# A change to a kernel

A Trainium2 kernel in raw Bass. Each change is traced through the code before it is run; then its result is given, and at the end why.

## The inputs

From the reference program:

~~~python
D_MODEL = 1024
BATCH = 1
SEQ = 512
DEPTH = 2
DEC_BATCH = 8
DEC_SEQ = 1
PAST_LEN = 256
PAGE_SIZE = 128
N_EVEN = (DEPTH + 1) // 2
N_ODD = DEPTH // 2
D_MIX = D_MODEL
H_A = 4
DV_A = D_MIX // 2 // H_A
DK_A = DV_A // 2
GLA_RANK = 16
GLA_TAU = 16.0
H_B = 4
DK_B = D_MIX // 2 // H_B
DV_B = DK_B
CONV_W = 4
H_C = 8
HD_C = D_MIX // 2 // H_C
D_RNN = D_MIX // 2
H_D = 8
BD_D = D_RNN // H_D
RG_C = 8.0
D_FF = ((8 * D_MODEL // 3 + 255) // 256) * 256
CHUNK = 64
Q_BLOCK = 128
EPS = 1e-6
EVEN_SIZES = (H_A * DK_A, H_A * DK_A, H_A * DV_A, H_A * DV_A, GLA_RANK, 3 * H_B * DK_B, H_B * DV_B, H_B, H_B)
ODD_SIZES = (H_C * HD_C, H_C * HD_C, H_C * HD_C, D_RNN, D_RNN)
D_IN_EVEN = sum(EVEN_SIZES)
D_IN_ODD = sum(ODD_SIZES)
kernel_name = 'hybrid_gla_gdn_stickbreak_rglru_macaron_step'
~~~

The reference program's inputs, by name, type and shape:

~~~text
x_prompt: float32 [1, 512, 1024]
x_sample: float32 [8, 1, 1024]
state_gla: float32 [1, 8, 4, 64, 128]
state_gdn: float32 [1, 8, 4, 128, 128]
state_gdn_conv: float32 [1, 8, 3, 1536]
cache_sb_k: float32 [1, 20, 128, 8, 64]
cache_sb_v: float32 [1, 20, 128, 8, 64]
state_rg_h: float32 [1, 8, 512]
state_rg_conv: float32 [1, 8, 3, 512]
page_table: int32 [8, 2]
ln_ffn: float32 [2, 2, 1024]
ffn_w_gate: float32 [2, 2, 1024, 2816]
ffn_w_up: float32 [2, 2, 1024, 2816]
ffn_w_down: float32 [2, 2, 2816, 1024]
ln_mix_e: float32 [1, 1024]
w_in_e: float32 [1, 1024, 3608]
gla_w_gate: float32 [1, 16, 256]
gla_b_gate: float32 [1, 256]
gla_onorm: float32 [1, 128]
gdn_conv_w: float32 [1, 4, 1536]
gdn_a_log: float32 [1, 4]
gdn_dt_bias: float32 [1, 4]
gdn_onorm: float32 [1, 128]
w_out_e: float32 [1, 1024, 1024]
ln_mix_o: float32 [1, 1024]
w_in_o: float32 [1, 1024, 2560]
sb_bias: float32 [1, 8]
rg_conv_w: float32 [1, 4, 512]
rg_conv_b: float32 [1, 512]
rg_w_a: float32 [1, 8, 64, 64]
rg_b_a: float32 [1, 512]
rg_w_x: float32 [1, 8, 64, 64]
rg_b_x: float32 [1, 512]
rg_lambda: float32 [1, 512]
w_out_o: float32 [1, 1024, 1024]
ln_final: float32 [1024]
~~~

## The kernel

This version passes the check below. Parts that the changes do not touch are left out, as marked.

~~~python
from contextlib import ExitStack
import concourse.bass as bass
from concourse import mybir
F32 = mybir.dt.float32
F32R = mybir.dt.float32r
BF16 = mybir.dt.bfloat16
I32 = mybir.dt.int32
ACT = mybir.ActivationFunctionType
ALU = mybir.AluOpType
AX = mybir.AxisListType
P = 128
EPS = 1e-6
# ... lines 13 to 20 left out
LN_EXP = "natural_log_exp_and_others"
STAGES = [("ffn", 0), ("mix_e", 0), ("ffn", 1), ("ffn", 2), ("mix_o", 0), ("ffn", 3)]
# ... lines 23 to 28 left out
def build_step(nc, i, o):
    TP = i["x_prompt"].shape[1]
    TS = i["x_sample"].shape[0]
    TOK = TP + TS
    HALF = TOK // 2
    DM = i["x_prompt"].shape[2]
    FF = i["ffn_w_gate"].shape[3]
    KD, KF = DM // P, FF // P
    NB = TP // P
    LAYERS = i["ln_ffn"].shape[0]
    HB = i["gdn_a_log"].shape[1]
    HA = i["state_gla"].shape[2]
# ... lines 41 to 43 left out
    HC = i["sb_bias"].shape[1]
    HDC = i["cache_sb_k"].shape[4]
    PAGES = i["page_table"].shape[1]
# ... lines 47 to 52 left out
    TAIL = CW - 1 + TS
    assert TOK % 4 == 0 and DM % P == 0 and FF % P == 0 and TP % P == 0 and KF % 2 == 0 and KD % 4 == 0
# ... lines 55 to 65 left out
    LAST_NORM = len(STAGES)
# ... lines 67 to 82 left out
    XW = DM // XG
# ... lines 84 to 112 left out
    with ctx:
        def sb(name, shape, dt=F32, stack=ctx):
            return stack.enter_context(nc.sbuf_tensor(name, shape, dt))
        def sem(name):
            return ctx.enter_context(nc.semaphore(name))
        ident = sb("ident", [P, P])
        ones = sb("ones", [P, P])
# ... lines 120 to 136 left out
        def banks(n, m):
            return PS[:, n:n + m, :].rearrange("p a b -> p (a b)")
# ... lines 139 to 150 left out
        xrow = sb("xrow", [P, NB, DM], F32, st)
        xsrow = sb("xsrow", [TS, DM], F32, st)
# ... lines 153 to 160 left out
        yrow = sb("yrow", [P, NB, DM], F32, st)
        ysrow = sb("ysrow", [TS, DM], F32, st)
# ... lines 163 to 225 left out
        OX, OY, OQ, OK, OV = 0, KR, 2 * KR, 2 * KR + KC, 2 * KR + 2 * KC
# ... lines 227 to 234 left out
        after = sb("after", [P, P], F32, st)
# ... lines 236 to 285 left out
        qaR = sb("qaR", [HA * TS, DV], F32, sample_at)
        sample_at.close()
        def slot_of(n):
            return tmp[:].rearrange("p a b -> p (a b)")[:, n * HB * P:(n + 1) * HB * P]
        def kd(c):
            return heads4(slot_of(c))
        qdA = slot_of(0).rearrange("p (r c) -> p r c", r=HP * TS)
        EG = heads4(slot_of(1))
        def L21(c):
            return tmp[0:C].rearrange("p a b -> p (a b)")[:, 2 * TOK + 16 + c * HB * C:2 * TOK + 16 + (c + 1) * HB * C]\
                .rearrange("p (h t) -> p h t", h=HB)
        def DTf(c):
            return heads4(cutB[:, c, 0:2].rearrange("p l h s -> p (l h s)"))
        def kb(c):
            return heads4(cutB[:, c, 2:4].rearrange("p l h s -> p (l h s)"))
        def vb(c):
            return heads4(X[:, c].rearrange("p l h s -> p (l h s)"))
        tails = cutB[0:TAIL, 2:4].rearrange("p c l h s -> p (c l h s)")[:, 0:QKV * P]
        rel0 = heads4(rstd[:, 0:TP])
        vn = rel0
        sqG, rnG = tmp[:, 0, :], tmp[:, 1, :]
        sqC, rnC = (T1[:, n:n + 2].rearrange("p c h s -> p (c h s)") for n in (0, 2))
        stB2 = relB
        x_loaded = [sem(f"x_loaded{n}") for n in range(XG)]
        p_loaded, s_loaded, x_turned = sem("p_loaded"), sem("s_loaded"), sem("x_turned")
        consts = sem("consts")
        setup_t, prm_ready = sem("setup_t"), sem("prm_ready")
        w_loaded = [sem(f"w_loaded{n}") for n in range(STAGE_SLOTS)]
        hi_ready, lo_ready, unit_done = sem("hi_ready"), sem("lo_ready"), sem("unit_done")
        x_ready, sq_ready, ssum_zero, ssum_added = sem("x_ready"), sem("sq_ready"), sem("ssum_zero"), sem("ssum_added")
        norm_sum, ln_ready, rstd_ready = sem("norm_sum"), sem("ln_ready"), sem("rstd_ready")
# ... lines 317 to 323 stand in the diff
        small_part = sem("small_part")
        pe_read, conv_step, silu_e = sem("pr_read_e"), sem("conv_step_e"), sem("silu_e")
        dve_chain, act_chain = sem("dve_chain"), sem("act_chain")
        gla_z, gla_sp, gla_r, gdn_sp, gates = (sem(n) for n in ("gla_z", "gla_sp", "gla_r", "gdn_sp", "gates"))
        hn_sq, hn_sum, hn_rn, hn_done = sem("hn_sq"), sem("hn_sum"), sem("hn_rn"), sem("hn_done")
        tail_row, tail_stored, e_stored = sem("tail_row"), sem("tail_stored"), sem("e_stored")
        col_t, col_ready = sem("col_t"), sem("col_ready")
        (ga_exp, ga_dif, ga_fac, ga_fac2, ga_att, ga_attc, ga_mask, ga_vt, ga_vtc, ga_kdt, ga_kdtc, ga_o, ga_oc,
         ga_s, ga_sc) = (sem("ga_" + n) for n in
            "exp dif fac fac2 att attc mask vt vtc kdt kdtc o oc s sc".split())
        (gb_in, gb_mask, gb_eg, gb_rel, gb_c1, gb_out, gb_qg, gb_dt0, gb_d0, gb_d0c, gb_t1, gb_t1c, gb_dd, gb_ddc, gb_zero,
         gb_kv, gb_kd, gb_kb, gb_w, gb_wc, gb_uc, gb_ws, gb_vn, gb_s, gb_sc, gb_o, gb_oc) = (
            sem("gb_" + n) for n in ("in mask eg rel c1 out qg dt0 d0 d0c t1 t1c dd ddc zero kv kd kb w wc uc ws vn s "
                                     "sc o oc").split())
        (sa_bc, sa_eg, sa_zero, sa_diag, sa_ks, sa_ksc, sa_kst, sa_qk, sa_vn, sa_r, sa_rc, sa_b, sa_kv, sa_st, sa_o) = (
            sem("sa_" + n) for n in "bc eg zero diag ks ksc kst qk vn r rc b kv st o".split())
        o_hi, o_lo = sem("o_hi"), sem("o_lo")
        o_loaded, o_stored = sem("o_loaded"), sem("o_stored")
        o_consts, CONSTS = consts, 3
        OWN = CONSTS + 12 + PAGES * TS
        po_read, conv_step_o, xo_ready = sem("pr_read_o"), sem("conv_step_o"), sem("xo_ready")
        rg_c1, rg_c2, rg_z, rg_sig, rg_u, rg_a, rg_m, rg_mult, rg_gelu, rg_od = (
            sem("rg_" + n) for n in "c1 c2 z sig u a m mult gelu od".split())
        kv_t, row_t = sem("kv_t"), sem("row_t")
        v_rows = sem("v_rows")
        k_rows = sem("k_rows")
        sk_z, sk_read, sk_ln, sk_sp, sk_acc, sk_sub, sk_w, sk_o, sk_oc = (
            sem("sk_" + n) for n in "z read ln sp acc sub w o oc".split())
        page_loaded = [sem(f"page_loaded{n}") for n in range(4)]
        q_saved, q_loaded = sem("q_saved"), [sem(f"q_loaded{n}") for n in range(2)]
        sm_kq, sm_ln, sm_w, sm_pv = (sem("sm_" + n) for n in "kq ln w pv".split())
        sm_step = sem("sm_step")
        sm_sum = sem("sm_sum")
# ... lines 357 to 362 left out
        def _(sp):
            def unit_free(u):
                sp.wait_ge(hi_ready, u - STAGE_SLOTS + 1)
                sp.wait_ge(lo_ready, u - STAGE_SLOTS + 1)
            def load(s, src, tiles=UNIT):
                slot = s % STAGE_SLOTS
                dst = stage[:, slot, 0:tiles * P].rearrange("p (k n) -> p k n", n=P)
                sp.dma_start(dst, src).then_inc(w_loaded[slot], 16)
            def tiled(w):
                return w.rearrange("(k p) n -> p k n", p=P)
            def small_rows():
                for dst, group, first in ((prow_a, ROWS_A, NF), (prow_b, ROWS_B, NA)):
                    for name, n in group:
                        r = PRM[name] - first
                        sp.dma_start(dst[r:r + n, :], rows(i[name])).then_inc(p_loaded, 16)
                sp.dma_start(hrow_g[:], i["state_gdn_conv"][0].rearrange("b w n -> (b w) n")).then_inc(s_loaded, 16)
                sp.dma_start(hrow_r[:], i["state_rg_conv"][0].rearrange("b w n -> (b w) n")).then_inc(s_loaded, 16)
                sp.dma_start(hrow_0[:], i["state_rg_h"][0]).then_inc(s_loaded, 16)
            def ffn_in(f):
# ... lines 382 to 392 left out
                loop(sp, 1 if f == 0 else 0, KF // 2, body)
            def ffn_down(f):
# ... lines 395 to 402 left out
                loop(sp, 0, KD // 4, body)
            def tiles4(b, w, column, first, last):
                def body(t):
                    for q in range(4):
                        unit_free(b + 4 * t + q)
                        load(b + q, w[:, :, bass.ds((4 * (t - first) + q) * P + column, P)])
                loop(sp, first, last, body)
            def mix_e():
                b, w = FIRST["mix_e0"], tiled(i["w_in_e"][0])
                qk, v = HA * DKA, HA * DV
                la = 2 * qk + 2 * v
                qkv = la + RANK
                ab = qkv + (QKV + HB) * P
                unit_free(b)
                slot = b % STAGE_SLOTS
                dst = stage[:, slot, :].rearrange("p (k n) -> p k n", n=P)
                sp.dma_start(dst[:, :, 0:RANK], w[:, :, la:la + RANK]).then_inc(small_part, 16)
                sp.dma_start(dst[:, :, 32:32 + HB], w[:, :, ab:ab + HB]).then_inc(small_part, 16)
                sp.wait_ge(small_part, 32)
                sp.dma_start(dst[:, :, 64:64 + HB], w[:, :, ab + HB:ab + 2 * HB]).then_inc(w_loaded[slot], 16)
                tiles4(b + 1, w, qkv, 0, 3)
                tiles4(b + 1, w, 0, 3, 6)
                tiles4(b + 1, w, qkv + QKV * P, 6, 7)
            for name, f in STAGES:
                if name == "ffn":
                    ffn_in(f)
                    ffn_down(f)
                elif name == "mix_e":
                    mix_e()
                    tiles4(FIRST["out_e0"], tiled(i["w_out_e"][0]), 0, 0, KD // 4)
                elif name == "mix_o":
                    b, w = FIRST["mix_o0"], tiled(i["w_in_o"][0])
# ... lines 435 to 452 stand in the diff
                    pool.affine_select(out=m, in_=m, compare_op=op, fill=0.0, base=base, pattern=pattern,
                                       channel_multiplier=mult).then_inc(e_consts, 1)
                    select.n += 1
                pool.wait_ge(unit_done, FIRST["mix_e0"])
                pool.dma_start(stB_s[:].rearrange("p b h v -> p (b h) v"),
                               i["state_gdn"][0].rearrange("b h k v -> k (b h) v")).then_inc(e_loaded, 16)
                pool.dma_start(wgate[:], i["gla_w_gate"][0]).then_inc(e_loaded, 16)
                pool.dma_start(gdnp[32:32 + HB, 0:1], i["gdn_dt_bias"].rearrange("a h -> h a")).then_inc(e_loaded, 16)
                pool.dma_start(gdnp[32:32 + HB, 1:2], i["gdn_a_log"].rearrange("a h -> h a")).then_inc(e_loaded, 16)
                pool.memset(masks[:], 0.0).then_inc(e_consts, 1)
                pool.memset(stA[:], 0.0).then_inc(e_consts, 1)
                pool.memset(stB[:], 0.0).then_inc(e_consts, 1)
                pool.wait_ge(e_consts, 3)
                for l in range(6):
                    half = masks[:, l, :].rearrange("p (n a b) -> p n a b", a=2, b=1 << l)
                    pool.memset(half[:, :, 1, :], 1.0).then_inc(e_consts, 1)
                select.n = 9
                select(masks[:, 0, :].rearrange("p (n a) -> p n a", a=2)[:, :, 1], ALU.is_equal, 0, [[-2, P // 2]], 1)
                for l in range(1, 6):
                    b = 1 << l
                    half = masks[:, l, :].rearrange("p (n a b) -> p n a b", a=2, b=b)[:, :, 1, :]
                    select(half, ALU.is_ge, 0, [[-2 * b, P // (2 * b)], [0, b]], 1)
                    select(half, ALU.is_ge, b - 1, [[2 * b, P // (2 * b)], [0, b]], -1)
                for c in range(NB):
                    pool.wait_ge(ga_attc, c + 1)
                    a = attT[:].rearrange("p a b t -> p (a b) t")
                    pool.affine_select(out=a, in_=a, compare_op=ALU.is_ge, fill=0.0, base=0,
                                       pattern=[[0, HA], [1, P]], channel_multiplier=-1).then_inc(ga_mask, 1)
                pool.wait_ge(sa_eg, 1)
                pool.wait_ge(ga_att, NB)
                pool.memset(kqd[:], 0.0).then_inc(sa_zero, 1)
                def save(dst, src):
                    pool.dma_start(dst, src).then_inc(e_stored, 16)
                pool.wait_ge(ga_sc, NB)
                pool.wait_ge(ga_oc, NB)
                for par in range(2):
                    src = i["state_gla"][0].rearrange("b (h q) k v -> q k (b h) v", q=2)[par]
                    pool.dma_start(stA_s[par * DKA:(par + 1) * DKA, :, :, :].rearrange("p b h v -> p (b h) v"), src)\
# ... lines 491 to 498 left out
                for c in range(NB):
                    pool.wait_ge(gb_out, 3 * c + 1)
                    pool.affine_select(out=qk_rel(c), in_=qk_rel(c), compare_op=ALU.is_ge, fill=0.0, base=0,
                                       pattern=[[0, HB], [1, P]], channel_multiplier=-1).then_inc(gb_mask, 1)
# ... lines 503 to 514 left out
            def mix_o():
# ... lines 516 to 520 left out
                pool.tensor_copy(ident16[:], ident[:]).then_inc(o_consts, 1)
# ... lines 522 to 524 left out
                for n, w in enumerate(("rg_w_a", "rg_w_x")):
                    for q in range(2):
                        src = i[w][0].rearrange("(m q) a b -> q a m b", q=2)[q]
                        half = slice(q * (P // 2), (q + 1) * (P // 2))
                        pool.dma_start(wrg[half, n, :, half], src).then_inc(o_loaded, 16)
                pool.affine_select(out=after[:], in_=after[:], compare_op=ALU.is_gt, fill=0.0, base=0,
                                   pattern=[[-1, P]], channel_multiplier=1).then_inc(o_consts, 1)
                pool.affine_select(out=upto[:], in_=upto[:], compare_op=ALU.is_ge, fill=0.0, base=0,
                                   pattern=[[-1, P]], channel_multiplier=1).then_inc(o_consts, 1)
                pool.affine_select(out=hide[:], in_=hide[:], compare_op=ALU.is_gt, fill=-FAR, base=0,
                                   pattern=[[1, P]], channel_multiplier=-1).then_inc(o_consts, 1)
                def load_q(b):
                    pool.dma_start(qrow[:, b % 2, :], q_rows[b:b + 1, :].to_broadcast([P, WC])).then_inc(q_loaded[b % 2], 16)
                def load_pages(g):
                    cache = i["cache_sb_v" if g >= TS else "cache_sb_k"]
                    for p in range(PAGES):
                        at = g % TS * PAGES + p
                        page = nc.values_load(ptab[0:1, at:at + 1], engines=[mybir.EngineType.Pool], min_val=0,
                                              max_val=POOL - 1,
                                              skip_runtime_bounds_check_because="the table names pages of the pool")
                        late = g >= TS + 4
                        pool.dma_start(late_pages[g % 4][:, p, :] if late else pages[:, g % 4, p, :],
                                       cache[0, bass.ds(page, 1)].rearrange("a t h d -> t (a h d)"))\
                            .then_inc((late_loaded if late else page_loaded)[g % 4], 16)
                def save(dst, src):
                    pool.dma_start(dst, src).then_inc(o_stored, 16)
                pool.wait_ge(o_loaded, 96)
                pool.wait_ge(rg_od, KR)
                pool.wait_ge(v_rows, 1)
                pool.dma_start(q_rows, rowS[:, 0, :]).then_inc(q_saved, 16)
                load_pages(0)
                load_pages(1)
                pool.wait_ge(q_saved, 16)
                load_q(0)
                load_q(1)
                load_pages(2)
                load_pages(3)
                pool.memset(smW[:], 0.0).then_inc(o_consts, 1)
                pool.memset(own[:], 0.0).then_inc(o_consts, 1)
                pool.memset(of_sample[:], 1.0).then_inc(o_consts, 1)
                pool.wait_ge(o_consts, CONSTS + 11)
                save(o["rgc_s"][0, :, 0:CW - 2, :], i["state_rg_conv"][0, :, 1:CW - 1, :])
                for n in range(TS):
                    pool.wait_ge(sm_kq, n + 1)
# ... lines 569 to 575 stand in the diff
                        save(o["sbk_p"][0, 0].rearrange("(c p) h d -> p c (h d)", p=P), ktok[:])
                    if n >= TS - 2:
                        load_pages(n + 6)
                    for b in range(2 * n, 2 * n + 2):
                        pool.affine_select(out=own[:], in_=own[:], compare_op=ALU.not_equal, fill=1.0, base=-HC * b,
                                           pattern=[[-1, HC]], channel_multiplier=1).then_inc(o_consts, 1)
                        pool.wait_ge(o_consts, CONSTS + 12 + b)
                each = of_sample[:].rearrange("p a b -> p (a b)")
                pool.affine_select(out=each, in_=each, compare_op=ALU.is_ge, fill=0.0, base=0,
                                   pattern=[[-HC, PAGES * TS]], channel_multiplier=1).then_inc(o_consts, 1)
                pool.wait_ge(o_consts, OWN)
                pool.affine_select(out=each, in_=each, compare_op=ALU.is_ge, fill=0.0, base=HC - 1,
                                   pattern=[[HC, PAGES * TS]], channel_multiplier=-1).then_inc(o_consts, 1)
                pool.wait_ge(o_stored, 48)
                for g in range(TS + 6, 2 * TS):
                    load_pages(g)
                pool.wait_ge(k_rows, NB + 4)
                save(o["rgh_p"][0], rowX[0:1, 0, :])
                save(o["rgh_s"][0], rowX[1:1 + TS, 0, :])
                save(o["rgc_p"][0, 0], rowX[0:CW - 1, 1, :])
                save(o["rgc_s"][0, :, CW - 2, :], rowX[CW - 1:TAIL, 1, :])
                save(o["sbk_s"][0, :, 0].rearrange("b h d -> b (h d)"), rowS[:, 1, :])
                save(o["sbv_s"][0, :, 0].rearrange("b h d -> b (h d)"), rowS[:, 2, :])
            for name, f in STAGES:
                if name == "mix_e":
# ... lines 601 to 613 stand in the diff
            if ("mix_o", 0) in STAGES:
                pool.wait_ge(o_stored, 16 * O_STORES)
        @block.scalar
        def _(act):
            def split(b, per, t, q):
                s = b + q
                act.wait_ge(w_loaded[s % STAGE_SLOTS], loads(b, per, t, q))
                if not isinstance(t, int) or s + per * t >= SPLIT_SLOTS:
                    act.wait_ge(unit_done, s + per * t - SPLIT_SLOTS + 1)
                act.activation(whi[:, s % SPLIT_SLOTS, :], stage[:, s % STAGE_SLOTS, :], ACT.Copy)\
                   .then_inc(hi_ready, 1)
            def split_ahead(b, per, t, q):
                if not isinstance(t, int) or b + per * t + q + LOOKAHEAD < UNITS:
                    split(b, per, t, q + LOOKAHEAD)
            def square(k, m, slot):
                act.wait_ge(x_ready, KD * k + m + 1)
                if not isinstance(m, int) or m >= 2 or k:
                    act.wait_ge(ssum_added, KD * k + m - 1)
                act.activation(tmp[:, slot, :], tile(xT, m), ACT.Square).then_inc(sq_ready, 1)
                if k < LAST_NORM:
# ... lines 634 to 640 stand in the diff
                act.wait_ge(ln_ready, k + 1)
                act.activation(rstd[:], rstd[:], ACT.Exp, scale=-0.5).then_inc(rstd_ready, 1)
                if k < LAST_NORM and STAGES[k][0] != "mix_o":
                    act.preload_act_table(ACT.Silu)
            def ffn_in(s, f):
                b = FIRST[f"in{f}"]
                before_it = STAGES[s - 1][0] if s else None
                if before_it == "mix_e":
                    act.wait_ge(e_stored, 16 * E_STORES)
                elif before_it == "mix_o":
                    act.wait_ge(o_stored, 16 * O_STORES)
                def body(t):
                    for a in range(2):
                        n = KF * f + 2 * t + a
                        if s or a or not isinstance(t, int) or t:
                            split_ahead(b, 4, t, 2 * a)
                        act.wait_ge(gate_read, n + 1)
                        act.activation(tmp[:, a, :], tmp[:, a, :], ACT.Silu).then_inc(gate_ready, 1)
                        split_ahead(b, 4, t, 2 * a + 1)
                        act.wait_ge(prod_ready, n + 1)
                        act.activation(act_h[:, bass.ds(2 * t + a, 1), :].rearrange("p a b -> p (a b)"),
                                       tmp[:, 2 + a, :], ACT.Copy).then_inc(act_hi, 1)
                body(0)
                loop(act, 1, KF // 2, body)
            def ffn_down(s, f):
                b = FIRST[f"down{f}"]
                def body(t):
                    for a in range(4):
                        for c in range(PARTS):
                            split_ahead(b, 4 * PARTS, t, PARTS * a + c)
                        square(s + 1, 4 * t + a, a % 2)
                if s + 1 == LAST_NORM:
# ... lines 673 to 718 left out
            def softplus_abs(dst, src, bias):
                link(act.activation(dst, src, ACT.Abs, bias=bias))
                link(act.activation(dst, dst, ACT.Exp, scale=-1.0))
                return act.activation(dst, dst, ACT.Ln, bias=1.0)
            def gdn_gates():
# ... lines 724 to 726 left out
                act.preload_act_table_set(LN_EXP)
# ... lines 728 to 735 left out
            def unit_norm(n, src):
                if n >= 2:
                    act.wait_ge(hn_sum, n - 1)
                act.activation(tmp[:, n % 2, :], src, ACT.Square).then_inc(hn_sq, 1)
            def unit_rn(n, scale):
# ... lines 741 to 743 left out
                link(act.activation(two(tmp[:, 2 + n % 2, :]), pair(n % 2), ACT.Ln, scale=scale, bias=EPS))
# ... lines 745 to 752 left out
            def gla_even(c):
                if c:
                    act.wait_ge(ga_vt, c)
                    act.activation(vtA[:].rearrange("p a b -> p (a b)"), banks(2, 1), ACT.Copy).then_inc(ga_vtc, 1)
                    act.wait_ge(ga_att, c)
                    act.activation(attT[:].rearrange("p a b t -> p a (b t)"), PS[:, 0:2, 0:HP * P], ACT.Copy)\
                       .then_inc(ga_attc, 1)
                    act.wait_ge(ga_kdt, c)
                    act.activation(kdtA[:].rearrange("p a b -> p (a b)"), banks(3, 1)[:, 0:HP * P], ACT.Copy)\
# ... lines 762 to 767 left out
            def gla_odd(c):
                if c:
                    act.wait_ge(ga_o, c)
                    act.activation(prE[:, AV:AV + HA, (c - 1) * P:c * P].rearrange("p (h q) t -> p q h t", q=2),
                                   PS[:, 4:6, 0:HP * P].rearrange("p q (h t) -> p q h t", h=HP), ACT.Copy)\
# ... lines 773 to 783 left out
            def gdn_inputs(c):
# ... lines 785 to 798 left out
                act.activation(colS[:, c, 3, :], rel[:, :, P - 1], ACT.Copy).then_inc(gb_c1, 1)
            def gdn_first(p):
                act.wait_ge(gb_d0, 2 * (p + 1))
                for cc in range(2):
                    act.activation(X[:, 2 * p + cc, 0].rearrange("p h s -> p (h s)"), level_bank(p, cc, 1)[:, 0:HB * C],
                                   ACT.Copy).then_inc(gb_d0c, 1)
            def level(p, l):
                act.wait_ge(gb_t1, 2 * (NTH[p, l] + 1))
                r = slice(C if l == 6 else 0, P)
                for cc in range(2):
                    act.activation(T1[r, 2 * p + cc].rearrange("p h s -> p (h s)"), level_bank(p, cc, 0)[r, 0:HB * C],
                                   ACT.Copy).then_inc(gb_t1c, 1)
            def key_copies(c):
# ... lines 812 to 815 left out
                for h in range(HB):
                    last = act.activation(kd(c)[:, h, :], banks(u, 1)[:, h * P:(h + 1) * P], ACT.Copy,
                                          scale=colS[:, c, 3, h:h + 1])
                last.then_inc(gb_kd, 1)
            def solved(c):
                u, t = 4 if c < 2 else 0, slice(c * P, (c + 1) * P)
                act.wait_ge(gb_w, 2 * c + 1)
                act.activation(prE[:, BK:BK + HB, t], heads4(banks(u + 2, 1)), ACT.Copy).then_inc(gb_wc, 1)
                act.wait_ge(gb_w, 2 * c + 2)
                act.activation(prE[:, BV:BV + HB, t], heads4(banks(u + 3, 1)), ACT.Copy).then_inc(gb_uc, 1)
            def gdn_output(c):
                t = slice(c * P, (c + 1) * P)
                act.wait_ge(gb_o, c + 1)
                act.activation(prE[:, BV:BV + HB, t], heads4(banks(6 + c % 2, 1)), ACT.Copy).then_inc(gb_oc, 1)
# ... lines 830 to 836 left out
            def squares(n, dst, src):
                act.activation(dst, src, ACT.Square).then_inc(hn_sq, 1)
            def root(n, dst, psum):
                act.wait_ge(hn_sum, n + 1)
                act.wait_ge(hn_done, n)
                link(act.activation(dst, psum, ACT.Ln, scale=1.0 / DV, bias=EPS))
                act.activation(dst, dst, ACT.Exp, scale=-0.5).then_inc(hn_rn, 1)
# ... lines 844 to 850 left out
            def gla_high(g):
                act.wait_ge(hn_done, 2 * HB + g + 1)
                act.activation(oE[:, AR + g, :], prE[:, AV + g, :], ACT.Copy).then_inc(o_hi, 1)
# ... lines 854 to 857 left out
            def samples_high():
                act.wait_ge(hn_done, NORM_E)
                act.activation(oE[:, BZ:BZ + HB, TP:TOK], prE[:, BV:BV + HB, TP:TOK], ACT.Copy).then_inc(o_hi, 1)
            def chunk_root(c):
                root(NORM_E + c, rnC, banks(6 + c % 2, 1))
            def chunk_high(c):
                t = slice(c * P, (c + 1) * P)
                act.wait_ge(hn_done, NORM_E + c + 1)
                act.activation(oE[:, BZ:BZ + HB, t], prE[:, BV:BV + HB, t], ACT.Copy).then_inc(o_hi, 1)
            def gdn():
# ... lines 868 to 871 left out
                act.preload_act_table_set(LN_EXP)
# ... lines 873 to 938 left out
            def samples_keys():
                act.wait_ge(sa_ks, 1)
                act.activation(kqR[:], banks(6, 1)[0:2 * HB * TS, P:P + DV], ACT.Copy).then_inc(sa_ksc, 1)
            def samples_e():
                act.wait_ge(sa_ks, 2)
                act.activation(qaR[:], banks(7, 1)[0:HA * TS, P:P + DV], ACT.Copy).then_inc(sa_ksc, 1)
                act.wait_ge(sa_r, 1)
                act.activation(vaR[:].rearrange("p a b -> p (a b)"), banks(6, 1)[0:TS, :], ACT.Copy).then_inc(sa_rc, 1)
                act.wait_ge(sa_r, 2)
                act.activation(vnR[:], banks(7, 1)[0:HB * TS, 2 * P:2 * P + DV], ACT.Copy).then_inc(sa_rc, 1)
            def update_products(j):
                act.wait_ge(sa_b, j + 1)
                for e in range(2):
# ... lines 952 to 956 left out
                    act.activation(kvS[:, n % 4, :], state_bank(j)[:, e * P:(e + 1) * P], ACT.Copy,
# ... lines 958 to 984 left out
            def rg_mult_root(m):
                act.preload_act_table_set(LN_EXP)
                act.wait_ge(rg_m, m + 1)
                link(act.activation(rgR[:, m, :], rgR[:, m, :], ACT.Ln, bias=1e-37))
                act.activation(rgR[:, m, :], rgR[:, m, :], ACT.Exp, scale=0.5).then_inc(rg_mult, 1)
            def key_rows():
                for n in range(NB):
                    act.wait_ge(kv_t, NB + n + 1)
                    act.activation(ktok[:, n, :], banks(KEY_BANKS[n], 1), ACT.Copy).then_inc(k_rows, 1)
            def row_out(n):
                act.wait_ge(row_t, 2 + n)
                dst = (rowX[0:1 + TS, 0, :], rowX[0:TAIL, 1, :], rowS[:, 1, :], rowS[:, 2, :])[n]
                act.activation(dst, banks(7, 1)[0:(1 + TS, TAIL, TS, TS)[n], :], ACT.Copy).then_inc(k_rows, 1)
            def stick():
                def softplus_parts(h):
# ... lines 1000 to 1009 left out
                    act.activation(skL[:], skL[:], ACT.Ln, bias=1.0).then_inc(sk_ln, 1)
# ... lines 1011 to 1013 left out
                def output(h):
                    r = slice(h % 2 * HDC, (h % 2 + 1) * HDC)
                    act.wait_ge(sk_o, h + 1)
                    act.activation(prO[r, OQ + h // 2, 0:TP], banks(6, 1)[r, :], ACT.Copy).then_inc(sk_oc, 1)
                    if h % 2:
                        act.wait_ge(sk_oc, h + 1)
                        act.activation(oO[:, OK + h // 2, 0:TP], prO[:, OQ + h // 2, 0:TP], ACT.Copy).then_inc(o_hi, 1)
                act.preload_act_table_set(LN_EXP)
# ... lines 1022 to 1024 left out
                for h in range(HC):
# ... lines 1026 to 1032 left out
                    if h < KR:
                        act.activation(oO[:, OX + h, :], prO[:, OY + h, :], ACT.Copy).then_inc(o_hi, 1)
# ... lines 1035 to 1053 left out
            def samples_o():
                act.wait_ge(sm_sum, 2)
                s = slice(TP, TOK)
                link(act.activation(prO[:, OQ:OQ + KC, s], banks(7, 1)[:, 0:KC * TS].rearrange("p (m b) -> p m b", m=KC),
                                    ACT.Copy))
                act.activation(oO[:, OK:OK + KC, s], prO[:, OQ:OQ + KC, s], ACT.Copy).then_inc(o_hi, 1)
# ... lines 1060 to 1068 left out
            for m in range(KD):
                if m % 2:
                    act.wait_ge(setup_t, 3 + m)
                    act.activation(xT[:, m, 0:TP], banks(TURNED[m % 4], 1), ACT.Copy).then_inc(x_turned, 1)
                    act.wait_ge(x_turned, m // 2 + 1)
                else:
                    act.wait_ge(x_ready, m + 2)
                act.activation(hh[:, m, :], xT[:, m, :], ACT.Copy, scale=col("ln_ffn", m)).then_inc(h_hi, 1)
                if m == 5:
                    split(1, 4, 0, 0)
            split(2, 4, 0, 0)
            for m in range(KD):
                if m >= 4:
                    act.wait_ge(ssum_added, m - 3)
                act.activation(tmp[:, m % 4, :], xT[:, m, :], ACT.Square).then_inc(sq_ready, 1)
            split(3, 4, 0, 0)
            for s, (name, f) in enumerate(STAGES):
                norm(s)
                if name == "ffn":
                    ffn_in(s, f)
                    ffn_down(s, f)
                elif name == "mix_e":
                    project_e()
                    gdn()
                    out_proj(s, "out_e0")
                elif name == "mix_o":
                    project_o()
                    stick()
                    samples_o()
                    out_proj(s, "out_o0")
            norm(LAST_NORM)
            for m in range(KD):
# ... lines 1101 to 1108 stand in the diff
                s = b + q
                slot = s % SPLIT_SLOTS
                dve.wait_ge(hi_ready, s + per * t + 1)
                if not isinstance(t, int) or s + per * t >= SPLIT_SLOTS:
                    dve.wait_ge(unit_done, s + per * t - SPLIT_SLOTS + 1)
                dve.tensor_tensor(wlo[:, slot, :], stage[:, s % STAGE_SLOTS, :], whi[:, slot, :].bitcast(F32),
                                  ALU.subtract).then_inc(lo_ready, 1)
            def split_ahead(b, per, t, q):
                if not isinstance(t, int) or b + per * t + q + LOOKAHEAD < UNITS:
                    split(b, per, t, q + LOOKAHEAD)
            def zero_sum(k):
                if k:
                    dve.wait_ge(norm_sum, k)
                dve.memset(ssum[:], 0.0).then_inc(ssum_zero, 1)
            def add_square(k, m, slot):
                if k < LAST_NORM:
                    dve.wait_ge(h_hi, KD * k + m + 1)
                    dve.scalar_tensor_tensor(out=tile(hl, m), in0=tile(xT, m), scalar=prm[:, bass.ds(m + NORM_PRM[k], 1)],
                                             in1=tile(hh, m).bitcast(F32), op0=ALU.mult, op1=ALU.subtract)\
                       .then_inc(h_lo, 1)
                dve.wait_ge(sq_ready, KD * k + m + 1)
                dve.wait_ge(ssum_zero, k + 1)
                if not isinstance(m, int) or m or k:
                    dve.wait_ge(ssum_added, KD * k + m)
                dve.tensor_tensor(ssum[:], ssum[:], tmp[:, slot, :], ALU.add).then_inc(ssum_added, 1)
            def last_norm():
                g = NORM_PRM[LAST_NORM]
                dve.wait_ge(rstd_ready, LAST_NORM + 1)
                for m in range(KD):
                    if m >= 4:
                        dve.wait_ge(y_t, SETUP_T + m - 3)
                    dve.scalar_tensor_tensor(out=tmp[:, m % 4, :], in0=xT[:, m, :], scalar=prm[:, g + m:g + m + 1],
                                             in1=rstd[:], op0=ALU.mult, op1=ALU.mult).then_inc(y_ready, 1)
            def take(dst, psum, scale=1.0):
                return dve.scalar_tensor_tensor(out=dst, in0=psum, scalar=scale, in1=two(rstd[:]), op0=ALU.mult,
# ... lines 1144 to 1180 left out
            def ffn_down(s, f):
# ... lines 1182 to 1188 left out
                if s + 1 == LAST_NORM:
# ... lines 1190 to 1261 left out
            def gdn_gates():
# ... lines 1263 to 1270 left out
                for c in range(NB):
                    t = slice(c * P, (c + 1) * P)
                    dve.tensor_tensor_scan(small[r, t], ones[r, :], g[:, t], 0.0, ALU.mult, ALU.add)
# ... lines 1274 to 1280 left out
                for a in range(2):
                    r = slice(a * C, (a + 1) * C)
                    dve.tensor_copy(blocks[r, 6, :], ident[r, r])
            def gla_gates():
                dve.wait_ge(silu_e, QKV)
                for h in range(HP):
# ... lines 1287 to 1290 left out
                    for c in range(NB):
                        t = slice(c * P, (c + 1) * P)
                        dve.tensor_tensor_scan(gG[:, h, t], ones[:], tmp[:, 2 + h, t], 0.0, ALU.mult, ALU.add)
# ... lines 1294 to 1387 left out
            def level(p, l):
                dve.wait_ge(gb_dd, 2 * (NTH[p, l] + 1))
                for cc in range(2):
                    c, part = 2 * p + cc, level_bank(p, cc, 1)
                    both = X[:, c].rearrange("p d h s -> p (d h s)")
                    if l < 5:
                        dve.tensor_tensor(both, both, part, ALU.subtract).then_inc(gb_ddc, 1)
                    elif l == 5:
                        n = HB * C
                        dve.tensor_tensor(both[:, 0:n], both[:, 0:n], part[:, 0:n], ALU.subtract)
                        dve.wait_ge(gb_zero, 2 * p + cc + 1)
                        for a in range(2):
                            r = slice(a * C, (a + 1) * C)
                            last = dve.tensor_tensor(DTf(c)[r, :, r], X[r, c, 1], heads4(part[r, n:2 * n]), ALU.subtract)
                        last.then_inc(gb_ddc, 1)
                    else:
                        dve.tensor_scalar(DTf(c)[0:C, :, C:P], heads4(part[0:C, 0:HB * C]), -1.0, None, ALU.mult)\
# ... lines 1405 to 1637 left out
            def stick():
                def softplus(h):
                    sp = skX[:, h % 2, :]
# ... lines 1641 to 1643 left out
                    link(dve.scalar_tensor_tensor(out=sp, in0=skZ[:, h % 3, :], scalar=0.0, in1=skL[:],
                                                  op0=ALU.max, op1=ALU.add))
                    x1, x2, x3 = (sp[:, at:at + w] for at, w in SCORE[1:])
# ... lines 1647 to 1698 left out
            def sample_softplus():
                z, sp, w = (smS[:, n] for n in range(3))
                dve.wait_ge(sm_ln, 1)
                link(dve.tensor_scalar(z, z, 0.0, None, ALU.max))
                dve.tensor_tensor(w, w, sp, ALU.subtract)
                dve.tensor_tensor(z, z, sp, ALU.add).then_inc(sm_step, 1)
# ... lines 1705 to 1744 left out
            dve.wait_ge(setup_t, 3 + KD)
            dve.tensor_copy(prm[:, NF:], banks(5, 1)[:, NF:NPRM]).then_inc(prm_ready, 1)
            dve.wait_ge(setup_t, 4 + KD)
            hist = banks(4, 1)
            n = TS * (CW - 1)
            dve.tensor_copy(histG[:].rearrange("p a b c -> p (a b c)"), hist[:, 0:QKV * n]).then_inc(prm_ready, 1)
            dve.tensor_copy(histR[:].rearrange("p a b c -> p (a b c)"), hist[:, QKV * n:(QKV + KR) * n])\
               .then_inc(prm_ready, 1)
            dve.tensor_copy(h0T[:].rearrange("p a b -> p (a b)"),
                            hist[:, (QKV + KR) * n:(QKV + KR) * n + KR * TS]).then_inc(prm_ready, 1)
            split(2, 4, 0, 0)
            dve.wait_ge(ssum_zero, 1)
            for m in range(KD):
                dve.wait_ge(sq_ready, m + 1)
                if m:
                    dve.wait_ge(ssum_added, m)
                dve.tensor_tensor(ssum[:], ssum[:], tmp[:, m % 4, :], ALU.add).then_inc(ssum_added, 1)
            split(3, 4, 0, 0)
            for s, (name, f) in enumerate(STAGES):
                if name == "ffn":
                    ffn_in(s, f)
                    ffn_down(s, f)
                elif name == "mix_e":
                    project_e(s)
                    turned_e()
                    gdn()
                    out_proj(s, "out_e0")
                elif name == "mix_o":
                    project_o(s)
                    stick()
# ... lines 1775 to 1780 stand in the diff
                slot = s % SPLIT_SLOTS
                pe.wait_ge(lo_ready, number + 1)
                for n, k in enumerate(order or range(tiles)):
                    if ready is not None:
                        ready(k)
                    mm = step(slot, k, rhs_hi, rhs_lo, psum, start and n == 0, stop and n == tiles - 1)
                mm.then_inc(unit_done, 1)
            def step(slot, k, rhs_hi, rhs_lo, psum, first, last):
                hi, lo = (w[:, slot, k * P:(k + 1) * P] for w in (whi, wlo))
                for w, x in ((hi, rhs_hi), (hi, rhs_lo), (lo, rhs_hi)):
                    for half in range(2):
                        mm = pe.matmul(psum[:, half, :], w, x(k)[:, half * HALF:(half + 1) * HALF],
                                       start=first and w is hi and x is rhs_hi, stop=last and w is lo)
                return mm
            def h_hi_tile(k):
                return hh[:, k, :]
            def h_lo_tile(k):
                return hl[:, k, :]
            def norm(k):
                if k == 0:
                    pe.wait_ge(prm_ready, 6)
                pe.wait_ge(ssum_added, KD * (k + 1))
                for half in range(2):
                    mm = pe.matmul(pair(3)[:, half, :], ones[:], ssum[:, half * HALF:(half + 1) * HALF],
                                   start=True, stop=True)
                mm.then_inc(norm_sum, 1)
            def ffn_in(s, f):
                b = FIRST[f"in{f}"]
                def body(t):
                    peeled = isinstance(t, int) and t == 0
# ... lines 1811 to 1893 left out
            def unit_sum(n):
# ... lines 1895 to 1897 left out
                for half in range(2):
                    mm = mm1(pair(n % 2)[:, half, :], ones[:], tmp[:, n % 2, half * HALF:(half + 1) * HALF])
# ... lines 1900 to 1952 left out
            def row_of(r, width=P):
                def of(rows):
                    return ident[0:rows, r:r + 1].to_broadcast([rows, width])
# ... lines 1956 to 1980 left out
            def gdn_first(p):
# ... lines 1982 to 1988 left out
                for tiles in TURNS:
                    mm = []
                    for h in range(HB):
                        for a, cc in tiles:
                            r = slice(a * C, (a + 1) * C)
                            mm.append(mm1(level_bank(p, cc, 1)[r, h * C:(h + 1) * C], X[r, 2 * p + cc, 1, h, :], ident[r, r]))
                mm[-1].then_inc(gb_d0, 1)
                mm[-2].then_inc(gb_d0, 1)
            def level_products(p, l):
# ... lines 1998 to 2003 left out
                if l > 1:
                    if p == 1 and l in (4, 5, 6):
                        for _ in range(3):
                            mm1(level_bank(p, 1, 0)[:, 0:P], ones[:], ident[:])
# ... lines 2008 to 2023 left out
            def gla_sum(g):
                pe.wait_ge(hn_sq, 2 * HB + g + 1)
                for half in range(2):
                    mm = mm1(pair(0)[:, half, :], ones[:], sqG[:, half * HALF:(half + 1) * HALF])
                mm.then_inc(hn_sum, 1)
            def samples_sum():
                pe.wait_ge(hn_sq, NORM_E)
                mm1(banks(0, 1)[:, 0:HB * TS], ones[:], qkS[:].rearrange("p h b -> p (h b)")).then_inc(hn_sum, 1)
            def chunk_sum(c):
                pe.wait_ge(hn_sq, NORM_E + c + 1)
                mm1(banks(6 + c % 2, 1), ones[:], sqC).then_inc(hn_sum, 1)
            def idle_products(p, n):
                for _ in range(n):
                    mm1(level_bank(p, 0, 1)[:, 0:P], ones[:], ident[:])
# ... lines 2038 to 2191 left out
            def samples_start():
# ... lines 2193 to 2201 left out
                mm1(banks(4, 1)[:, P:P + R], ones[:], qkS[:].rearrange("p h b -> p (h b)"))
                for q in range(2):
                    r = slice(q * DKA, (q + 1) * DKA)
                    mm = mm1(banks(4 + q, 1)[:, 0:HP * TS], ones[r, :], qkA[r].rearrange("p h b -> p (h b)"))
# ... lines 2206 to 2229 left out
            def update_rows(j):
# ... lines 2231 to 2233 left out
                if j < STEPS_A:
                    for q in range(2):
                        mm = mm1(out[q * DKA:(q + 1) * DKA, 0:HP * P], ident[0:TS, j:j + 1].to_broadcast([TS, DKA]),
# ... lines 2237 to 2267 left out
            def stick():
# ... lines 2269 to 2274 left out
                def row(n):
# ... lines 2276 to 2280 left out
                    for m in range(KR):
                        src = (lambda: prO[:, OX + m, TP - 1:TOK], lambda: tailO[:, m, :], lambda: prO[:, OK + m, TP:TOK],
                               lambda: prO[:, OV + m, TP:TOK])[n]()
                        mm = turn(banks(7, 1)[0:(1 + TS, TAIL, TS, TS)[n], m * P:(m + 1) * P], src, P)
# ... lines 2285 to 2301 left out
                def sums(h):
                    sp = skX[:, h % 2, :]
                    x1, x2, x3 = (sp[:, at:at + w] for at, w in SCORE[1:])
# ... lines 2305 to 2308 left out
                    for n, (at, w) in enumerate(SCORE):
                        acc = banks(3, 3)[:, at:at + w]
                        mm = pe.matmul(acc, upto[:], sp[:, at:at + w], start=True, stop=n == NB - 1)
                        to = P
                        for x, size in later[n] if n < NB - 1 else ():
                            mm = pe.matmul(acc[:, to:to + size], ones[:], x, start=False, stop=to + size == w)
# ... lines 2315 to 2349 left out
            def sample_sums():
# ... lines 2351 to 2353 left out
                for p in range(PAGES):
                    acc = banks(7, 1)[:, p * n:(p + 1) * n]
                    mm = pe.matmul(acc, after[:], x[p], start=True, stop=p == PAGES - 1)
                    for later in range(p + 1, PAGES):
                        mm = pe.matmul(acc, ones[:], x[later], start=False, stop=later == PAGES - 1)
# ... lines 2359 to 2380 left out
            def turn(dst, src, n):
                return pe.transpose(dst, src, ident[0:n, 0:n])
            pe.wait_ge(consts, 3)
# ... lines 2384 to 2439 left out
            norm(LAST_NORM)
            for m in range(KD):
                pe.wait_ge(y_ready, PRM_READY + m + 1)
                if m >= 4:
                    pe.wait_ge(y_row, m - 3)
# ... lines 2445 to 2448 left out
                mm.then_inc(y_t, 1)
_OUTS = ["y_prompt", "y_sample", "gla_p", "gla_s", "gdn_p", "gdn_s", "gcv_p", "gcv_s",
# ... lines 2451 to 2477 left out
~~~

## The check

Each version is built for the chip and then run in the instruction-level simulator with its race detector on. The run must end, and the outputs must be finite and agree with the reference within bounds. A version can fail by a data race, a semaphore race, a deadlock, NaN or inf, wrong values, a read of memory that it has not written, or a refusal by the build. The simulator fills memory that was never written with NaN and refuses most reads of bytes that still belong to an earlier tile.

## Change 1, to the kernel above

~~~diff
--- before.py
+++ after.py
@@ -317,7 +317,7 @@
         h_hi, h_lo = sem("h_hi"), sem("h_lo")
         gate_read, gate_ready, up_read, prod_ready, act_hi, act_lo = (
             sem(n) for n in "gate_read gate_ready up_read prod_ready act_hi act_lo".split())
-        y_row, stored = sem("y_row"), sem("stored")
+        y_row, ys_row, stored = sem("y_row"), sem("ys_row"), sem("stored")
         y_t, SETUP_T = setup_t, 4 + KD
         y_ready, PRM_READY = prm_ready, 6
         e_free, e_loaded, e_consts = sem("e_free"), sem("e_loaded"), sem("e_consts")
@@ -435,18 +435,16 @@
                     tiles4(b, w, 3 * WC, 0, 2 * KR // 4)
                     tiles4(b, w, 0, 2 * KR // 4, O_TILES // 4)
                     tiles4(FIRST["out_o0"], tiled(i["w_out_o"][0]), 0, 0, KD // 4)
+            for a in range(4):
+                sp.wait_ge(y_row, KD // 4 * (a + 1))
+                part = slice(a * DM // 4, (a + 1) * DM // 4)
+                sp.dma_start(o["y_prompt"][0].rearrange("(b p) n -> p b n", p=P)[:, :, part], yrow[:, :, part])\
+                  .then_inc(stored, 16)
+            sp.wait_ge(ys_row, 2)
+            sp.dma_start(o["y_sample"][:, 0, :], ysrow[:]).then_inc(stored, 16)
+            sp.wait_ge(stored, 80)
         @block.gpsimd
         def _(pool):
-            stores = 0
-            def store(dst, src):
-                nonlocal stores
-                stores += 1
-                pool.dma_start(dst, src).then_inc(stored, 16)
-            pool.memset(ones[:], 1.0).then_inc(consts, 1)
-            pool.memset(ident[:], 1.0).then_inc(consts, 1)
-            pool.wait_ge(consts, 2)
-            pool.affine_select(out=ident[:], in_=ident[:], compare_op=ALU.is_equal, fill=0.0, base=0,
-                               pattern=[[-1, P]], channel_multiplier=1).then_inc(consts, 1)
             def mix_e():
                 def select(m, op, base, pattern, mult):
                     pool.wait_ge(e_consts, select.n)
@@ -569,7 +567,7 @@
                     if n + 2 < TS:
                         load_q(n + 2)
                     load_pages(n + 4)
-                    if n == TS // 2:
+                    if n == TS - 2:
                         pool.wait_ge(v_rows, 1 + NB)
                         save(o["sbv_p"][0, 0].rearrange("(c p) h d -> p c (h d)", p=P), vtok[:])
                         pool.wait_ge(k_rows, NB)
@@ -601,13 +599,6 @@
                     mix_e()
                 elif name == "mix_o":
                     mix_o()
-            for a in range(2):
-                pool.wait_ge(y_row, KD // 2 * (a + 1))
-                part = slice(a * DM // 2, (a + 1) * DM // 2)
-                store(o["y_prompt"][0].rearrange("(b p) n -> p b n", p=P)[:, :, part], yrow[:, :, part])
-            pool.wait_ge(y_row, KD + 2)
-            store(o["y_sample"][:, 0, :], ysrow[:])
-            pool.wait_ge(stored, 16 * stores)
             if ("mix_e", 0) in STAGES:
                 pool.wait_ge(e_stored, 16 * E_STORES)
                 pool.wait_ge(tail_stored, 32)
@@ -634,7 +625,10 @@
                     act.activation(tile(hh, m), tile(xT, m), ACT.Copy, scale=prm[:, bass.ds(m + NORM_PRM[k], 1)])\
                        .then_inc(h_hi, 1)
             def norm(k):
-                act.preload_act_table(ACT.Ln)
+                if k < LAST_NORM:
+                    act.preload_act_table(ACT.Ln)
+                else:
+                    act.preload_act_table_set(LN_EXP)
                 act.wait_ge(norm_sum, k + 1)
                 act.activation(two(rstd[:]), pair(3), ACT.Ln, scale=1.0 / DM, bias=EPS)\
                    .then_inc(ln_ready, 1)
@@ -1101,8 +1095,6 @@
                 act.wait_ge(y_t, SETUP_T + m + 1)
                 act.activation(yrow[:, :, m * P:(m + 1) * P], banks(m % 4, 1).rearrange("p (b n) -> p b n", b=NB), ACT.Copy)\
                    .then_inc(y_row, 1)
-            for a in range(2):
-                act.activation(ysrow[:, a * 512:(a + 1) * 512], banks(4 + a, 1)[0:TS, :], ACT.Copy).then_inc(y_row, 1)
         @block.vector
         def _(dve):
             def split(b, per, t, q):
@@ -1775,6 +1767,9 @@
                     samples_o()
                     out_proj(s, "out_o0")
             last_norm()
+            dve.wait_ge(y_t, SETUP_T + KD)
+            for a in range(2):
+                dve.tensor_copy(ysrow[:, a * 512:(a + 1) * 512], banks(4 + a, 1)[0:TS, :]).then_inc(ys_row, 1)
         @block.tensor
         def _(pe):
             def unit(s, number, rhs_hi, rhs_lo, tiles, psum, start, stop, ready=None, order=None):
~~~

### Trace

1. The diff, hunk by hunk.
 - a. Semaphores: `ys_row` is added next to `y_row` and `stored`.
 - b. SP tail: four quarter stores of `yrow` behind `y_row`, one store of `ysrow` behind `ys_row`, then a wait on `stored`. The same hunk, at the head of the GpSimd block, removes `store`, the memsets of `ones` and `ident`, a wait on `consts`, and the `affine_select` on `ident`.
 - c. GpSimd `mix_o`: `n == TS // 2` becomes `n == TS - 2`, which moves the `vtok` and `ktok` stores.
 - d. GpSimd tail: the `y_prompt` and `y_sample` stores and their `stored` wait go away.
 - e. ScalarE `norm`: the last norm preloads the set `LN_EXP`, the others still preload for `ACT.Ln`.
 - f. ScalarE tail: the two copies into `ysrow` go.
 - g. VectorE tail: a wait on `y_t`, then two `tensor_copy` from PSUM banks 4 and 5 into `ysrow`, each incrementing `ys_row`.

2. Hunk a with g. `ys_row` is a fresh semaphore. VectorE increments it twice (a = 0, 1) and SP waits for 2. The count matches, and only one engine increments it.

3. Hunk b, SP stores. KD = 1024/128 = 8, so the waits are `y_row` 2, 4, 6, 8. ScalarE increments `y_row` once per m, for 8 in all. Trip a = 0 needs m = 0 and 1 and stores columns 0:256, which are exactly those two 128-column tiles. Trip a = 2 needs 6 and stores 512:768; trip a = 3 needs 8 and stores 768:1024. ScalarE finishes its writes in its own order, and each increment sits on the copy itself. Five DMAs at 16 each give 80, matching `sp.wait_ge(stored, 80)`. Only the full total is waited for, so the sharing of one semaphore by DMAs in flight does not mislead it.

4. Hunk g, operands and banks. VectorE may read PSUM, and the output is SBUF with start partition 0. `banks(4 + a, 1)[0:TS, :]` is 8 by 512, the same shape as `ysrow[:, a*512:(a+1)*512]`. The wait is SETUP_T + KD, the count after all eight final `y_t` increments, so the TensorE writes of the loop are complete. ScalarE is then reading only `banks(m % 4, 1)`, banks 0 to 3. Could the two engines meet in a bank? Banks 4 and 5 are disjoint from 0 to 3, so no collision follows from these lines. The matmul or transpose lines that fill banks 4 and 5 are left out, but the removed ScalarE copies read the same banks after the same last count.

5. Hunk c. TS = 8, so the stores move from trip n = 4 to n = 6. At n = 6 the next printed line, `if n >= TS - 2`, calls `load_pages(12)`, late because 12 >= TS + 4, into `late_pages[0]`. The two saves precede it. Could the late page buffers overlay `vtok` or `ktok`? The definition of `late_pages` is left out. The first `save` of `rgc_s` plus these two gives 48, still matched by `pool.wait_ge(o_stored, 48)` after the loop. That wait stands before g = 14 and 15, whereas g = 12 and 13 were already issued inside the loop after the stores at n = 4. An overlap cannot be decided from the printed lines.

6. Hunk e. The last norm runs Ln, then Exp with scale -0.5. The Trainium skill's ScalarE page on activation LUTs states that `natural_log_exp_and_others` holds both functions, so one load serves the pair; Copy is filler in every set. No value changes.

7. Hunk d. The removed `y_row` wait of KD + 2 = 10 is gone along with the two increments that supplied 9 and 10. The remaining users, PE's `y_row, m - 3` (at most 4) and SP's 8, stay reachable.

8. Hunk b again, for what was removed at the head of the GpSimd block. The old lines were `pool.memset(ones[:], 1.0).then_inc(consts, 1)`, `pool.memset(ident[:], 1.0).then_inc(consts, 1)`, a wait for 2, and `affine_select(...).then_inc(consts, 1)`. They raised `consts` to 3. The added lines contain no replacement, and no other hunk increments `consts`. The block now opens straight into `def mix_e()`, a definition only.

9. Who waits on it? TensorE: `pe.wait_ge(consts, 3)`, right after `turn` is defined and before its setup transposes. Is there another increment of `consts` that could reach 3? `o_consts, CONSTS = consts, 3` makes `o_consts` an alias, so the `mix_o` increments count. With CONSTS = 3 as the base already spent before `mix_o`, the passing counts leave no extra setup increment from an unseen line: the three old ones fill the base exactly.

10. Can GpSimd arrive in `mix_o` to supply them by the alias? Its STAGES loop calls `mix_e()` first, and that starts with `pool.wait_ge(unit_done, FIRST["mix_e0"])`. `unit_done` is incremented by `mm.then_inc(unit_done, 1)` in TensorE's `unit`, and reaches that count only after the whole first feed-forward stage. TensorE is held at `consts` 0 of 3. So GpSimd waits for TensorE and TensorE for GpSimd, on every schedule.

11. The others follow. ScalarE's `act.wait_ge(setup_t, 3 + m)` needs TensorE's setup transposes, VectorE's `setup_t` waits likewise, and SP runs out of free stage slots and later needs `y_row`. Could a read of unwritten `ones` or `ident` be met first? The printed readers are TensorE products behind the held wait and VectorE lines such as `blocks[r, 6, :]` in the even mixer, which lies behind stalled stages. So NaN from those buffers is not reached.

12. Weighing. The store split, the PSUM evacuation on VectorE and the table set all close; the overlay question of step 5 lies far downstream and is only possible. The missing `consts` increments are certain and stop TensorE before its first transpose. The forecast is a hang.

Verdict before the run: it deadlocks (chance of passing: 3 in 100).

### Result

The version deadlocked.

~~~text
DeadlockException: Deadlock detected!
simulate(): machine quiescent with 7 timeline(s) still parked — deadlock:
  Core 0: PL waits for PE, PE waits for PL.
  The program has branches, so an instruction said to be still to come may never run.
  Core 0: PL is stuck at I-1135 (DMACopy, kernel.py:455): unit_done (Sem114) is 0 and must be >= 68. PE I-7123 (Matmult, kernel.py:1787) would add 1, but comes 115 instructions after I-6993, where PE is stuck; 140 more instructions would add to it.
  Core 0: PE is stuck at I-6993 (EventSemaphore, just before kernel.py:2377): consts (Sem107) is 0 and must be >= 3. PL I-1215 (Memset, kernel.py:515) would add 1, but comes 52 instructions after I-1135, where PL is stuck; 28 more instructions would add to it.
  Core 0: SP is stuck at I-71 (DMACopy, kernel.py:370): lo_ready (Sem113) is 0 and must be >= 1. DVE I-3898 (TensorTensor, kernel.py:1106) would add 1, but comes 4 instructions after I-3891, where DVE is stuck; 144 more instructions would add to it.
  Core 0: DVE is stuck at I-3891 (TensorCopy, kernel.py:1722): setup_t (Sem108) is 0 and must be >= 1. PE I-6994 (Matmult, kernel.py:2377) would add 1, but comes 1 instruction after I-6993, where PE is stuck; 19 more instructions would add to it.
  Core 0: ACT is stuck at I-1607 (EventSemaphore, just before kernel.py:1070): prm_ready (Sem109) is 0 and must be >= 2. DVE I-3891 (TensorCopy, kernel.py:1722) would add 1, but DVE is stuck at it; 13 more instructions would add to it.
~~~

## Trying a fix

Steps 8 to 10 found it: PE is parked at I-6993 with `consts` (Sem107) at 0 of 3, and PL at I-1135 with `unit_done` at 0 of 68. The three removed GpSimd producers must return ahead of `mix_e()`.

~~~diff
--- before.py
+++ after.py
@@ -446,4 +446,9 @@
         @block.gpsimd
         def _(pool):
+            pool.memset(ones[:], 1.0).then_inc(consts, 1)
+            pool.memset(ident[:], 1.0).then_inc(consts, 1)
+            pool.wait_ge(consts, 2)
+            pool.affine_select(out=ident[:], in_=ident[:], compare_op=ALU.is_equal, fill=0.0, base=0,
+                               pattern=[[-1, P]], channel_multiplier=1).then_inc(consts, 1)
             def mix_e():
                 def select(m, op, base, pattern, mult):
~~~

`consts` reaches 3 without any wait on TensorE, and `ones` and `ident` are filled before `pe.wait_ge(consts, 3)` passes. The base of 3 behind `CONSTS` holds again. The old `store` helper stays out, since SP now stores the outputs. What the deadlock may have hidden is the later `vtok` and `ktok` store beside the late pages, and the VectorE copies into `ysrow`; the final waits appear to cover both, though the buffer placement is left out. Chance of passing: 89 in 100.

The patched version passed the check.

The run confirms that the patch cures the deadlock: the patched version passed, though not on a chip. The five added lines use only GpSimd's own `consts` wait and add no order beyond the kernel before the change. No overlap is given up, and the other hunks stay, `store` still removed. The quarter stores, the VectorE copies and the moved `vtok` and `ktok` stores passed together; no run tested one alone.

## Why change 1 failed

A wait needs an increment that does not itself lie behind that wait. The rule comes from the code and the message. Before the change the three increments at the head of the GpSimd block met it: they depended on no other engine. An increment through an alias counts only where it can be reached. A chip would hang too (not run): the Trainium skill's page on debugging hangs lists unsatisfiable semaphore waits as a cause.

The trace in hindsight. The forecast was right. Steps 8 to 10 decided it.

Step 11 names a later wait for ScalarE, "`act.wait_ge(setup_t, 3 + m)` needs TensorE's setup transposes"; the message has ScalarE parked at `prm_ready`, which must be at least 2. Its VectorE wait on `setup_t` and SP's stall for free slots match the message. Its list of printed readers also leaves out GpSimd's `pool.tensor_copy(ident16[:], ident[:])` in `mix_o`; that line lies behind the held `mix_e`, so the conclusion stands.

Step 5 rested on the left-out definition of `late_pages`, and step 4 on the left-out lines that fill banks 4 and 5. The patched version keeps both changes, and the simulator reported no fault there; that settles nothing about a chip.

To carry over. When a diff removes instructions at the head of an engine's block, list each semaphore increment that goes with them and find every wait on it. An alias that also increments the semaphore helps only if its instructions can be reached without that wait having passed.
